# A change to a kernel

A Trainium2 kernel in raw Bass. Each change is traced through the code before it is run; then its result is given, and at the end why.

## The inputs

From the reference program:

~~~python
D_MODEL = 1024
BATCH = 1
SEQ = 1024
DEPTH = 1
HEAD_DIM = 64
N_SB_HEADS = 6
DIL_GROUPS = ((128, 1), (512, 4), (2048, 16))
HG = 2
N_DIL_HEADS = HG * len(DIL_GROUPS)
N_X_HEADS = 4
N_MEM = 256
D_FF = 2816
N_BUCKETS = 32
MAX_DISTANCE = 2048
Q_BLOCK = 128
EPS = 1e-6
N_BRANCH = 3
SB_W = N_SB_HEADS * HEAD_DIM
DIL_W = N_DIL_HEADS * HEAD_DIM
DIL_OUT_W = HG * HEAD_DIM
X_W = N_X_HEADS * HEAD_DIM
IN_COLS = 3 * SB_W + 3 * DIL_W + X_W + N_BRANCH * D_MODEL
kernel_name = "hybrid_gated_stickbreak_dilated_memory_macaron"
_drawn_inputs = setup_inputs
def setup_inputs(seed: int = 0) -> dict:
    key = jax.random.key(seed)
    ks = jax.random.split(key, 24)
    f32 = jnp.float32
    def w(k, shape, fan_in, mult=1.0):
        return jax.random.normal(k, shape, f32) * (mult * fan_in ** -0.5)
    def gain(k, shape):
        return 1.0 + 0.05 * jax.random.normal(k, shape, f32)
    return {
        "x": jax.random.normal(ks[0], (BATCH, SEQ, D_MODEL), f32),
        "mem": jax.random.normal(ks[1], (BATCH, N_MEM, D_MODEL), f32),
        "rel_bias": 0.2 * jax.random.normal(ks[2], (N_BUCKETS, N_DIL_HEADS), f32),
        "ffn1_norm": gain(ks[3], (DEPTH, D_MODEL)),
        "ffn1_w_gu": w(ks[4], (DEPTH, D_MODEL, 2 * D_FF), D_MODEL),
        "ffn1_w_down": w(ks[5], (DEPTH, D_FF, D_MODEL), D_FF),
        "mix_norm": gain(ks[6], (DEPTH, D_MODEL)),
        "mem_norm": gain(ks[7], (DEPTH, D_MODEL)),
        "w_in": w(ks[8], (DEPTH, D_MODEL, IN_COLS), D_MODEL),
        "w_mem_kv": w(ks[9], (DEPTH, D_MODEL, 2 * X_W), D_MODEL),
        "dil_q_gain": gain(ks[10], (DEPTH, HEAD_DIM)),
        "dil_k_gain": gain(ks[11], (DEPTH, HEAD_DIM)),
        "x_q_gain": gain(ks[12], (DEPTH, HEAD_DIM)),
        "x_k_gain": gain(ks[13], (DEPTH, HEAD_DIM)),
        "w_br_sb": w(ks[14], (DEPTH, SB_W, D_MODEL), SB_W),
        "w_br_dil": w(ks[15], (DEPTH, DIL_OUT_W, D_MODEL), DIL_OUT_W),
        "w_br_x": w(ks[16], (DEPTH, X_W, D_MODEL), X_W),
        "w_out": w(ks[17], (DEPTH, D_MODEL, D_MODEL), D_MODEL),
        "ffn2_norm": gain(ks[18], (DEPTH, D_MODEL)),
        "ffn2_w_gu": w(ks[19], (DEPTH, D_MODEL, 2 * D_FF), D_MODEL),
        "ffn2_w_down": w(ks[20], (DEPTH, D_FF, D_MODEL), D_FF),
    }
def setup_inputs(seed=0):
    import zlib
    import numpy as np
    out = dict(_drawn_inputs(seed))
    spreads = {}
    factors = {'rel_bias': 26.037,
     'ffn1_norm': 2.728,
     'mem_norm': 8.0,
     'dil_q_gain': 8.0,
     'dil_k_gain': 8.0,
     'x_q_gain': 8.0,
     'x_k_gain': 8.0,
     'ffn2_norm': 3.089}
    for name, (base, spread) in spreads.items():
        noise = np.random.default_rng([zlib.crc32(name.encode()), seed]).standard_normal(out[name].shape)
        drawn = base * np.exp(spread * noise) if base else spread * noise
        out[name] = jnp.asarray(drawn.astype(out[name].dtype))
    for name, factor in factors.items():
        out[name] = (out[name] * factor).astype(out[name].dtype)
    return out
~~~

## The kernel

This version passes the check below. Parts that the changes do not touch are left out, as marked.

~~~python
from contextlib import ExitStack
import numpy as np
import concourse.bass as bass
from concourse import mybir
P = 128
D = 1024
S = 1024
DT = D // P
FF = 2816
FT = FF // P
MEM = 256
MB = MEM // P
# ... lines 13 to 15 left out
EPS = 1e-6
NEG = -1e30
GT = 2
NGRP = FT // GT
# ... lines 20 to 29 stand in the diff
U_OUT = U_MERGE + 4 * DT
U_FFN2 = U_OUT + DT
UNITS = U_FFN2 + FFN_UNITS
BR = (HS * HD + 2 * HD + HX * HD) // P
BR_OF = ((0, 3), (3, 4), (4, 6))
# ... lines 35 to 37 left out
TOE = 1408
TOE_KINDS = ((2, 0, 8, 256, 0), (1, 0, 8, 256, 256), (1, -4, 8, 256, 512), (1, 4, 8, 256, 768), (0, 128, 1, 384, 1024))
BIAS_AT = ((0, 0, P), (1, P, P), (2, 2 * P, P), (0, 3 * P, P), (3, 4 * P, P), (1, 5 * P, P), (4, 6 * P, 2 * P))
BIAS_W = 8 * P
# ... lines 42 to 49 left out
PR_SB, PR_QX, PR_DIL = 4, 13, 15
PR_BESIDE = PR_SB + 3
def count_before(kinds, n):
    return sum(k in kinds for k, _ in PROJ[:n])
# ... lines 54 to 60 stand in the diff
    return proj_pair(n) if n >= PR_BESIDE else 3 if n < PR_SB else 2
SB_BESIDE = {PR_BESIDE + 3 * pair + i: 16 * pair + 5 * i for pair in range(2) for i in range(3)}
SB_BESIDE.update({PR_QX: 32, PR_QX + 1: 39, PR_DIL: 46})
K_TILES = (0, 2, 4, 6, 7, 8)
# ... lines 65 to 73 left out
def layer(nc, x, mem, weights, gains, head_gains, rel_bias, consts, onehot, out):
    ctx = ExitStack()
    with ctx:
        base = -(-nc.sbuf_base // 64) * 64
        def at(name, off, shape, dt=F32):
            return nc.alloc_sbuf_tensor_at(name, shape, dt, offset=base + off)
        def sem(name):
            return ctx.enter_context(nc.semaphore(name))
        K = 1024
        XT = 0
        HH, HL = 32 * K, 64 * K
        RAW = 96 * K
        WH, WL = RAW + 4 * K * NRAW, RAW + 4 * K * (NRAW + NW)
        MISC = WL + 4 * K * NW
        AR = MISC + 7936
        xT = at("xT", XT, [P, DT, S])
        h_hi = at("h_hi", HH, [P, DT, S], F32R)
        h_lo = at("h_lo", HL, [P, DT, S], F32R)
        raw = at("raw", RAW, [P, NRAW, 1024])
        w_hi = at("w_hi", WH, [P, NW, 8, P], F32R)
        w_lo = at("w_lo", WL, [P, NW, 8, P], F32R)
        cst = at("cst", MISC, [P, 7, P])
        ident, _, _, ones, head_ones, causal, neg_mask = (cst[:, i, :] for i in range(7))
        mkT = at("mkT", MISC + 3584, [P, 2, MEM])
        mv = at("mv", MISC + 3584 + 2048, [P, MB, MEM])
        sm = MISC + 3584 + 4096
        g32 = at("g32", sm, [P, 4, DT])
        small = at("small", sm + 128, [P, 22])
# ... lines 102 to 115 stand in the diff
        a_lo = at("a_lo", AR + 16 * K, [P, 2 * GT, S], F32R)
        silu = at("silu", AR + 32 * K, [P, 2, S])
        glu = at("glu", AR + 40 * K, [P, 2, S])
# ... lines 119 to 125 stand in the diff
        o_x = at("o_x", AR + 16 * K, [P, 2, S])
        sb_q = at("sb_q", AR + 24 * K, [P, 2, S])
        sb_k = at("sb_k", AR + 32 * K, [P, 2, S])
# ... lines 129 to 140 left out
        bias = at("bias", AR + 36 * K, [P, 2, BIAS_W])
# ... lines 142 to 163 left out
        ps = ctx.enter_context(nc.psum_tensor("ps", [P, 4, 1024], F32))
        x_keep = nc.dram_tensor("x_keep", (P, DT * S), F32, kind="Internal").ap()
        toe_row = nc.dram_tensor("toe_row", (2, TOE), F32, kind="Internal").ap()
        toe_keep = nc.dram_tensor("toe_keep", (2, P, TOE), F32, kind="Internal").ap()
# ... lines 168 to 174 stand in the diff
        raw_in = [sem(f"raw_in{i}") for i in range(NRAW)]
        hi_done, split_done, unit_done = sem("hi_done"), sem("split_done"), sem("unit_done")
        toe_done, toe_kept, toe_out, toe_spread = sem("toe_done"), sem("toe_kept"), sem("toe_out"), sem("toe_spread")
        bias_in = [sem("bias_in0"), sem("bias_in1")]
        m_ss_done, m_rs_done, m_scaled = sem("m_ss_done"), sem("m_rs_done"), sem("m_scaled")
        m_turned, mT_done, mT_hi_done, mT_split = sem("m_turned"), sem("mT_done"), sem("mT_hi_done"), sem("mT_split")
        x_turned, xT_done = sem("x_turned"), sem("xT_done")
        sq_done, acc_done, ss_done = sem("sq_done"), sem("acc_done"), sem("ss_done")
        ln_done, rstd_done, newton = sem("ln_done"), sem("rstd_done"), sem("newton")
        h_hi_done, h_ready = sem("h_hi_done"), sem("h_ready")
        gate_scaled, up_scaled, silu_done = sem("gate_scaled"), sem("up_scaled"), sem("silu_done")
        glu_done, a_hi_done, a_ready = sem("glu_done"), sem("a_hi_done"), sem("a_ready")
        down_done, down_added = sem("down_done"), sem("down_added")
        pr_copied, pr_sq_done = sem("pr_copied"), sem("pr_sq_done")
        pr_aux, pr_ln, pr_rstd, pr_newton, pr_final = (sem(f"pr_{n}") for n in ("aux", "ln", "rstd", "newton", "final"))
        x_kept, x_back_in = sem("x_kept"), sem("x_back_in")
        sb_z, sb_abs, sb_exp, sb_ln = sem("sb_z"), sem("sb_abs"), sem("sb_exp"), sem("sb_ln")
        sb_soft, sb_sp_ready, sb_sum_ready = sem("sb_soft"), sem("sb_sp_ready"), sem("sb_sum_ready")
        tri_ready, sb_sum_hi, sb_sum_split, sb_sp_hi, sb_sp_split = (
            sem(n) for n in ("tri_ready", "sb_sum_hi", "sb_sum_split", "sb_sp_hi", "sb_sp_split"))
        sb_cum, sb_a_ready, sb_av, sb_o = sem("sb_cum"), sem("sb_a_ready"), sem("sb_av"), sem("sb_o")
# ... lines 196 to 209 left out
        def after(eng, s, value):
            if not isinstance(value, int) or value > 0:
                eng.wait_ge(s, value)
        def at_turn(k, i, step=BODY):
            return k if i is None else step * i + k
# ... lines 215 to 260 left out
            return d_st[:, kind, i // 8, head, c:c + 1]
        block = ctx.enter_context(nc.Block())
        @block.sync
# ... lines 264 to 277 stand in the diff
                    sp.dma_start(raw[:, r, :], weights[bass.ds(NRAW * i + r, 1)].rearrange("a p n -> p (a n)")
                                 ).then_inc(raw_in[r], 16)
            for m in range(DT):
                sp.wait_ge(y_ready, m + 1)
                sp.dma_start(out[:, m * P:(m + 1) * P].rearrange("(b p) c -> p b c", p=P),
                             y_nat[:, :, m * P:(m + 1) * P]).then_inc(y_out, 16)
            sp.wait_ge(y_out, 16 * DT)
# ... lines 285 to 326 left out
        def _(act):
            def split_hi(k, i=None):
                if i is None and k >= UNITS:
                    return
                act.wait_ge(raw_in[k % NRAW], 16 * (at_turn(k // NRAW, i, BODY // NRAW) + 1))
                after(act, unit_done, at_turn(k, i) - NW + 1)
                nc.scalar.activation(w_hi[:, k % NW].rearrange("p a b -> p (a b)"), raw[:, k % NRAW, :],
                                     ACT.Copy).then_inc(hi_done, 1)
            def square(r, k):
                if k > 2:
                    act.wait_ge(acc_done, 7 * r + k - 2)
                nc.scalar.activation(sq[:, k % 2, :] if k else acc[:], xT[:, k, :], ACT.Square).then_inc(sq_done, 1)
            def gain_hi(k, gain):
                nc.scalar.activation(h_hi[:, k, :], xT[:, k, :], ACT.Copy, scale=g32[:, gain, k:k + 1]).then_inc(h_hi_done, 1)
            def rstd(r):
                act.wait_ge(ss_done, r + 1)
                nc.scalar.activation(rB[:], ps[:, 3, :], ACT.Ln, bias=eps_d[:, 0:1]).then_inc(ln_done, 1)
                act.wait_ge(ln_done, r + 1)
                nc.scalar.activation(rB[:], rB[:], ACT.Exp, scale=-0.5).then_inc(rstd_done, 1)
                act.wait_ge(rstd_done, 2 * r + 1)
# ... lines 347 to 359 stand in the diff
                        for q in range(GT):
                            ffn_tile(k + 2 * q, t0 + GT * (1 + half) + q, i)
                        for q in range(GT):
                            split_hi(k + 2 * GT + q + AHEAD, i)
                for q in range(GT - 1):
                    split_hi(u0 + FFN_UNITS - GT + q + AHEAD)
            def proj_square(n):
                kind, w = PROJ[n]
                pr_sq, pr_rs, pr_vT = pr_mem if n < PR_SB else pr_x
                if kind == "norm":
                    act.wait_ge(pr_copied, n + 1)
                    after(act, pr_final, aux_before(n))
                    nc.scalar.activation(pr_sq[:, 0:w], proj_dest(n), ACT.Square).then_inc(pr_sq_done, 1)
            def proj_rstd(n):
                kind, w = PROJ[n]
                pr_sq, pr_rs, pr_vT = pr_mem if n < PR_SB else pr_x
                if kind == "norm":
                    i = count_before(("norm",), n)
                    act.wait_ge(pr_aux, aux_before(n) + 1)
                    nc.scalar.activation(pr_rs[:, 0:w], ps[:, aux_pair(n), 0:w], ACT.Ln, bias=eps_h[:, 0:1]).then_inc(pr_ln, 1)
                    act.wait_ge(pr_ln, i + 1)
                    nc.scalar.activation(pr_rs[:, 0:w], pr_rs[:, 0:w], ACT.Exp, scale=-0.5).then_inc(pr_rstd, 1)
                    act.wait_ge(pr_rstd, 2 * i + 1)
                    nc.scalar.activation(pr_sq[:, 0:w], pr_rs[:, 0:w], ACT.Square).then_inc(pr_rstd, 1)
            def projections(n0, n1):
                for n in range(n0, n1):
                    split_hi(proj_unit(n) + AHEAD)
                    if n > n0:
                        proj_rstd(n - 1)
# ... lines 389 to 431 stand in the diff
            rstd(1)
            def load_bias(hh):
                for kind, c, w in BIAS_AT:
                    src = bass.AP(toe_keep.tensor, hh * P * TOE + TOE_KINDS[kind][4] + P - 1, [[TOE - 1, P], [1, w]])
                    act.dma_start(bias[:, hh, c:c + w], src).then_inc(bias_in[hh], 16)
# ... lines 437 to 441 left out
            def sb_explog(s):
# ... lines 443 to 449 left out
                nc.scalar.activation(sb_l[:, s % 2, a:], sb_l[:, s % 2, a:], ACT.Exp, scale=-1.0).then_inc(sb_exp, 1)
                act.wait_ge(sb_exp, s + 1)
                nc.scalar.activation(sb_l[:, s % 2, a:], sb_l[:, s % 2, a:], ACT.Ln, bias=1.0).then_inc(sb_ln, 1)
# ... lines 453 to 543 left out
        def _(dve):
            def split_lo(k, i=None):
                if i is None and k >= UNITS:
                    return
                dve.wait_ge(hi_done, at_turn(k, i) + 1)
                nc.vector.tensor_tensor(w_lo[:, k % NW].rearrange("p a b -> p (a b)"), raw[:, k % NRAW, :],
                                        w_hi[:, k % NW].rearrange("p a b -> p (a b)").bitcast(F32),
                                        ALU.subtract).then_inc(split_done, 1)
            def gain_lo(r, k, gain):
                dve.wait_ge(h_hi_done, DT * r + k + 1)
                nc.vector.scalar_tensor_tensor(out=h_lo[:, k, :], in0=xT[:, k, :], scalar=g32[:, gain, k:k + 1],
                                               in1=h_hi[:, k, :].bitcast(F32), op0=ALU.mult, op1=ALU.subtract
                                               ).then_inc(h_ready, 1)
            def newton_rstd(r):
                dve.wait_ge(rstd_done, 2 * r + 2)
                nc.vector.scalar_tensor_tensor(out=sq[:, 0, :], in0=ps[:, 3, :], scalar=D * EPS, in1=sq[:, 0, :],
                                               op0=ALU.add, op1=ALU.mult).then_inc(newton, 1)
                dve.wait_ge(newton, 3 * r + 1)
                nc.vector.tensor_scalar(sq[:, 0, :], sq[:, 0, :], -0.5, 1.5, ALU.mult, ALU.add).then_inc(newton, 1)
# ... lines 563 to 579 stand in the diff
                dve.wait_ge(glu_done, count + 1)
                nc.vector.tensor_copy(a_hi[:, slot, :], glu[:, t % 2, :]).then_inc(a_hi_done, 1)
                if between:
                    between()
                dve.wait_ge(a_hi_done, count + 1)
                nc.vector.tensor_tensor(a_lo[:, slot, :], glu[:, t % 2, :], a_hi[:, slot, :].bitcast(F32),
                                        ALU.subtract).then_inc(a_ready, 1)
            def add_tile(g, k, m, i=None):
                if m < DT - 1:
                    dve.wait_ge(down_done, at_turn((DT - 1) * g + m + 1, i, 2 * (DT - 1)))
                else:
                    dve.wait_ge(unit_done, at_turn(k + 1, i))
                nc.vector.tensor_tensor(xT[:, m, :], xT[:, m, :], ps[:, 2 + m % 2, :], ALU.add).then_inc(down_added, 1)
            def add_down(g, k, m0=0, i=None, finish=None):
                for m in range(m0, DT):
                    if m == 2:
                        split_lo(k - 1 + AHEAD, i)
                    add_tile(g, k, m, i)
                    if finish:
                        finish(m)
# ... lines 600 to 607 stand in the diff
                        g, last = g0 + half, k + 3 * GT - 1
                        for q in range(GT):
                            glu_tile(k + 2 * q + 1, t0 + GT * (1 + half) + q, GT * (1 - half) + q, i,
                                     (lambda: add_tile(g, last, 0, i)) if q == GT - 1 else None)
                        add_down(g, last, 1, i)
                add_down(g0 + NGRP - 1, u0 + FFN_UNITS - 1, finish=finish)
            def proj_copy(n):
                kind, w = PROJ[n]
                pr_sq, pr_rs, pr_vT = pr_mem if n < PR_SB else pr_x
                dve.wait_ge(unit_done, proj_unit(n) + 1)
                src = ps[:, proj_pair(n), 0:w]
                if kind == "turn":
                    after(dve, pr_aux, aux_before(n))
                to = pr_vT[:, 0:w] if kind == "turn" else proj_dest(n)
                if is_residue(n):
                    nc.vector.tensor_tensor(in_slots(to), by_residue(src), by_residue(rB[:]), ALU.mult).then_inc(pr_copied, 1)
                elif n < PR_SB:
                    nc.vector.tensor_copy(to, src).then_inc(pr_copied, 1)
                elif kind == "copy" and (n - PR_SB) % 3 == 0:
                    nc.vector.scalar_tensor_tensor(out=to, in0=src, scalar=HD ** -0.5, in1=rB[:],
                                                   op0=ALU.mult, op1=ALU.mult).then_inc(pr_copied, 1)
                else:
                    nc.vector.tensor_tensor(to, src, rB[:], ALU.mult).then_inc(pr_copied, 1)
            def proj_final(n):
# ... lines 632 to 635 left out
                if kind == "norm":
                    dve.wait_ge(pr_rstd, 2 * i + 2)
                    nc.vector.scalar_tensor_tensor(out=pr_sq[:, 0:w], in0=src, scalar=HD * EPS, in1=pr_sq[:, 0:w],
                                                   op0=ALU.add, op1=ALU.mult).then_inc(pr_newton, 1)
                    c = proj_gain(n)
                    nc.vector.scalar_tensor_tensor(out=proj_dest(n), in0=proj_dest(n), scalar=hg[:, c:c + 1],
                                                   in1=pr_rs[:, 0:w], op0=ALU.mult, op1=ALU.mult).then_inc(pr_newton, 1)
                    dve.wait_ge(pr_newton, 3 * i + 2)
                    nc.vector.tensor_scalar(pr_sq[:, 0:w], pr_sq[:, 0:w], -0.5, 1.5, ALU.mult, ALU.add).then_inc(pr_newton, 1)
                    dve.wait_ge(pr_newton, 3 * i + 3)
                    nc.vector.tensor_tensor(proj_dest(n), proj_dest(n), pr_sq[:, 0:w], ALU.mult).then_inc(pr_final, 1)
                elif kind == "turn":
                    dve.wait_ge(pr_aux, a + 1)
                    nc.vector.tensor_copy(proj_dest(n), src.rearrange("p (b c) -> p b c", c=P)).then_inc(pr_final, 1)
# ... lines 650 to 656 left out
            nc.vector.memset(eps_d[:], D * EPS).then_inc(consts_ready, 1)
            nc.vector.memset(eps_h[:], HD * EPS).then_inc(consts_ready, 1)
            nc.vector.memset(rel[32:33, :], -NEG).then_inc(consts_ready, 1)
            dve.wait_ge(rel_in, 16)
# ... lines 661 to 700 stand in the diff
                z = ps[:, 0, :].rearrange("p (b m) -> p b m", b=4)
                dve.wait_ge(xa_z, n + 1)
                after(dve, xa_prob, n)
# ... lines 704 to 706 left out
                nc.vector.tensor_tensor(x_p[:], z, x_max[:].unsqueeze(2).to_broadcast([P, 4, MEM]),
                                        ALU.subtract).then_inc(xa_sub, 1)
            def x_divide(n):
# ... lines 710 to 714 left out
                nc.vector.tensor_tensor(x_p[:], x_p[:], x_rden[:].unsqueeze(2).to_broadcast([P, 4, MEM]),
                                        ALU.mult).then_inc(xa_prob, 1)
# ... lines 717 to 859 left out
            for m in range(DT):
                split_lo(U_OUT + m + AHEAD)
                dve.wait_ge(unit_done, U_OUT + m + 1)
                nc.vector.tensor_tensor(xT[:, m, :], x_back[:, m, :], ps[:, 2 + m % 2, :], ALU.add).then_inc(x_added, 1)
# ... lines 864 to 868 left out
        def _(pe):
            def mm(o, a, b, start, stop):
                return pe.matmul(o, a, b, start=start, stop=stop, skip_group_check=True)
            def product(pair, slot, hi, lo, width, tiles=DT, w0=0, there=None, k0=0, k1=None):
                halves = [(c, min(c + 512, width)) for c in range(0, width, 512)]
                for k in range(k0, tiles if k1 is None else k1):
                    if there:
                        there(k)
                    first, final = k == 0, k == tiles - 1
                    for c, d in halves:
                        mm(ps[:, pair, c:d], w_hi[:, slot, w0 + k, :], hi(k)[:, c:d], first, False)
                        mm(ps[:, pair, c:d], w_hi[:, slot, w0 + k, :], lo(k)[:, c:d], False, False)
                    for c, d in halves:
                        last = mm(ps[:, pair, c:d], w_lo[:, slot, w0 + k, :], hi(k)[:, c:d], False, final)
                return last
            def hh(k):
# ... lines 885 to 897 stand in the diff
                for m in range(DT):
                    pair = 2 + m % 2
                    if m >= 2 or i is None:
                        pe.wait_ge(down_added, at_turn(DT * g, i, 2 * DT) + m - 1)
# ... lines 902 to 910 left out
                    else:
                        last.then_inc(unit_done, GT)
                    if finish:
# ... lines 914 to 922 stand in the diff
                        for q in range(GT):
                            gate_up(k + 2 * q, t0 + GT * (1 + half) + q, i)
                        down(g0 + half, k + 2 * GT, GT * half, i)
                down(g0 + NGRP - 1, u0 + FFN_UNITS - GT, 0, finish=finish)
# ... lines 927 to 933 stand in the diff
                    pe.wait_ge(x_added, DT)
                for c in (0, 512):
                    last = mm(ps[:, 3, c:c + 512], ones, acc[:, c:c + 512], True, True)
                last.then_inc(ss_done, 1)
            def proj(n, hi, lo, there=None, k0=0, k1=DT):
                kind, w = PROJ[n]
                if k0 == 0:
                    pe.wait_ge(split_done, proj_unit(n) + 1)
                    if n < PR_BESIDE:
                        after(pe, pr_copied, n if n < PR_SB else n - 1)
                    else:
                        before = n if n <= PR_DIL else n - 1
                        pe.wait_ge(pr_copied, before)
                        pe.wait_ge(pr_final, aux_before(before))
                last = product(proj_pair(n), proj_unit(n) % NW, hi, lo, w, there=there, k0=k0, k1=k1)
                if k1 == DT:
                    last.then_inc(unit_done, 1)
            def proj_aux(n):
                kind, w = PROJ[n]
                pr_sq, pr_rs, pr_vT = pr_mem if n < PR_SB else pr_x
                i, a, to = count_before(("norm",), n), aux_before(n), aux_pair(n)
                if kind == "norm":
                    pe.wait_ge(pr_sq_done, i + 1)
                elif kind == "turn":
                    pe.wait_ge(pr_copied, n + 1)
                if kind != "copy":
                    after(pe, pr_final, a)
                if kind == "norm":
                    for c in range(0, w, 512):
                        d = min(w, c + 512)
                        last = mm(ps[:, to, c:d], head_ones, pr_sq[:, c:d], True, True)
                    last.then_inc(pr_aux, 1)
                elif kind == "turn":
                    for b in range(w // P):
                        last = pe.transpose(ps[:, to, b * P:(b + 1) * P], pr_vT[:, b * P:(b + 1) * P], ident)
                    last.then_inc(pr_aux, 1)
            def projections(n0, n1, hi, lo, there=None):
                for n in range(n0, n1):
                    proj(n, hi, lo, there if n == n0 else None)
                    if n == n0:
                        norm_sum(1)
# ... lines 975 to 1008 stand in the diff
                after(pe, sb_a_ready, s - 1)
                for c, d in bank_pieces(j * P, S):
                    last = mm(ps[:, s % 2, c:d], sb_k[r:r + HD, buf, j * P:(j + 1) * P], sb_q[r:r + HD, buf, c:d], True, False)
                last.then_inc(sb_z, 1)
            def sb_cumulate(s):
# ... lines 1014 to 1026 left out
                mm(ps[:, s % 2, j * P:(j + 1) * P], ident, neg_mask, False, True).then_inc(sb_cum, 1)
# ... lines 1028 to 1048 left out
            for s in range(48):
                products, aux_of = beside_products(s), beside_sb(s, 5)
                if products:
                    n, k0, k1 = products
# ... lines 1053 to 1145 left out
            for m in range(DT):
# ... lines 1147 to 1159 left out
                for b in range(3):
# ... lines 1161 to 1164 left out
                    k0, k1 = BR_OF[b]
# ... lines 1166 to 1187 left out
    exact, last, farthest = 16, 31, 2048
# ... lines 1189 to 1207 left out
def column_units(w, tiles):
    n = w.shape[0] // P
    return [w[:, c * P:(c + 1) * P].reshape(n, P, P).transpose(1, 0, 2).reshape(P, n * P) for c in tiles]
def swiglu_units(w_gu, w_down):
    def gu(g):
        return column_units(w_gu, [c for t in range(GT * g, GT * g + GT) for c in (t, FT + t)])
    def down(g):
        return [w_down[f * P:(f + 1) * P] for f in range(GT * g, GT * g + GT)]
    units = gu(0)
    for g in range(1, NGRP):
# ... lines 1218 to 1224 stand in the diff
        units += column_units(w_in, [20 + b * DT + m for b in range(3)])
        units += [np.pad(column_units(w_br, [m])[0], ((0, 0), (0, (DT - BR) * P)))]
    units += column_units(w_out, range(DT)) + swiglu_units(f2_gu, f2_down)
    return np.ascontiguousarray(np.stack(units))
_ORDER = ["x", "mem", "weights", "gains", "head_gains", "rel_bias", "consts", "onehot"]
def kernel(**inputs):
# ... lines 1231 to 1234 left out
    arrays = {
# ... lines 1236 to 1240 left out
        "head_gains": np.stack([np.tile(a[n][0], 2) for n in ("dil_q_gain", "dil_k_gain", "x_q_gain", "x_k_gain")], axis=1),
# ... lines 1242 to 1252 left out
~~~

## The check

Each version is built for the chip and then run in the instruction-level simulator with its race detector on. The run must end, and the outputs must be finite and agree with the reference within bounds. A version can fail by a data race, a semaphore race, a deadlock, NaN or inf, wrong values, a read of memory that it has not written, or a refusal by the build. The simulator fills memory that was never written with NaN and refuses most reads of bytes that still belong to an earlier tile.

## Change 1, to the kernel above

~~~diff
--- before.py
+++ after.py
@@ -20,10 +20,11 @@
 NRAW, NW = 2, 3
 AHEAD = 2
 BODY = 6 * GT
-U_MEM = 0
-U_FFN1 = U_MEM + 4
+U_MEM = (2, 3, 5, 7)
+U_FIRST = ((0, 1), (4, 6))
+U_LOOP1 = 8
 FFN_UNITS = 3 * FT
-U_SB = U_FFN1 + FFN_UNITS
+U_SB = len(U_MEM) + FFN_UNITS
 U_QX = U_SB + 9
 U_DIL = U_QX + 2
 U_MERGE = U_DIL + 9
@@ -54,7 +55,7 @@
 def aux_before(n):
     return count_before(("norm", "turn"), n)
 def proj_unit(n):
-    return U_MEM + n if n < PR_SB else U_SB + n - PR_SB
+    return U_MEM[n] if n < PR_SB else U_SB + n - PR_SB
 def proj_pair(n):
     return 2 if n < PR_SB else n % 2 if n < PR_BESIDE else 3 if n < PR_DIL else 3 - (n - PR_DIL) % 2
 def aux_pair(n):
@@ -102,14 +103,14 @@
         hg, m_ss, m_rs, x_max, x_den, x_rden = (small[:, i:i + w] for i, w in ((0, 4), (4, MB), (6, MB), (8, 4), (12, 4), (16, 4)))
         eps_d, eps_h = (small[:, i:i + 1] for i in range(20, 22))
         x_nat = at("x_nat", HH, [P, DT, 8, P])
-        g_raw = at("g_raw", AR + 50 * K, [P, 4, DT])
-        hg_raw = at("hg_raw", AR + 50 * K + 128, [P, 4])
-        m_nat = at("m_nat", HL, [P, MB, D])
-        m_sq = at("m_sq", HL + 8 * K, [P, D])
-        mT = at("mT", HL + 12 * K, [P, DT, MEM])
+        g_raw = at("g_raw", AR, [P, 4, DT])
+        hg_raw = at("hg_raw", AR + 128, [P, 4])
+        m_nat = at("m_nat", AR + 8 * K, [P, MB, D])
+        m_sq = at("m_sq", AR + 44 * K, [P, D])
+        mT = at("mT", AR + 24 * K, [P, DT, MEM])
         oh = at("oh", AR + 32 * K, [33, TOE])
-        mT_hi = at("mT_hi", AR, [P, DT, MEM], F32R)
-        mT_lo = at("mT_lo", AR + 8 * K, [P, DT, MEM], F32R)
+        mT_hi = at("mT_hi", AR + 48 * K, [P, DT, MEM], F32R)
+        mT_lo = at("mT_lo", AR + 24 * K, [P, DT, MEM], F32R)
         rel = at("rel", AR + 16 * K, [33, 6])
         toe = at("toe", AR + 17 * K, [2, TOE])
         a_hi = at("a_hi", AR, [P, 2 * GT, S], F32R)
@@ -119,7 +120,7 @@
         sq = at("sq", AR + 56 * K, [P, 2, S])
         acc = at("acc", AR + 64 * K, [P, S])
         rB = at("rB", AR + 68 * K, [P, S])
-        pr_mem = [at(f"pr_mem{i}", AR + (46 + i) * K, [P, MEM]) for i in range(3)]
+        pr_mem = [at(f"pr_mem{i}", AR + (4 + i) * K, [P, MEM]) for i in range(3)]
         pr_x = [at(f"pr_x{i}", AR + (56 + 4 * i) * K, [P, S]) for i in range(3)]
         o_sb = at("o_sb", AR, [P, 3, S])
         o_dil = at("o_dil", AR + 12 * K, [P, S])
@@ -168,7 +169,7 @@
         d_st_keep = nc.dram_tensor("d_st_keep", (2, 2, S), F32, kind="Internal").ap()
         d_f_keep = nc.dram_tensor("d_f_keep", (2, 2, S), F32, kind="Internal").ap()
         x_in = [sem(f"x_in{i}") for i in range(8)]
-        mem_in, cst_in, gain_in, hgain_in = sem("mem_in"), sem("cst_in"), sem("gain_in"), sem("hgain_in")
+        mem_in, ident_in, cst_in, gain_in, hgain_in = (sem(n) for n in ("mem_in", "ident_in", "cst_in", "gain_in", "hgain_in"))
         onehot_in, rel_in = sem("onehot_in"), sem("rel_in")
         consts_ready = sem("consts_ready")
         gains_ready = sem("gains_ready")
@@ -264,14 +265,15 @@
         def _(sp):
             sp.dma_start(rel[0:32, :], rel_bias).then_inc(rel_in, 16)
             sp.dma_start(oh[:], onehot).then_inc(onehot_in, 16)
-            sp.dma_start(m_nat[:], mem.rearrange("(b p) d -> p b d", p=P)).then_inc(mem_in, 16)
-            sp.dma_start(cst[:], consts).then_inc(cst_in, 16)
-            sp.dma_start(hg_raw[:], head_gains).then_inc(hgain_in, 16)
+            sp.dma_start(ident, consts[:, 0, :]).then_inc(ident_in, 16)
             sp.dma_start(g_raw[:], gains).then_inc(gain_in, 16)
-            for r in range(NRAW):
-                sp.dma_start(raw[:, r, :], weights[r]).then_inc(raw_in[r], 16)
             for k in range(DT):
                 sp.dma_start(x_nat[:, k], x[:, k * P:(k + 1) * P].rearrange("(b p) c -> p b c", p=P)).then_inc(x_in[k], 16)
+                if k < NRAW:
+                    sp.dma_start(raw[:, k, :], weights[k]).then_inc(raw_in[k], 16)
+            sp.dma_start(m_nat[:], mem.rearrange("(b p) d -> p b d", p=P)).then_inc(mem_in, 16)
+            sp.dma_start(cst[:, 1:7, :], consts[:, 1:7, :]).then_inc(cst_in, 16)
+            sp.dma_start(hg_raw[:], head_gains).then_inc(hgain_in, 16)
             with sp.Fori(1, UNITS // NRAW) as i:
                 for r in range(NRAW):
                     sp.wait_ge(split_done, NRAW * i + r - NRAW + 1)
@@ -347,13 +349,16 @@
                 nc.scalar.activation(sq[:, 0, :], rB[:], ACT.Square).then_inc(rstd_done, 1)
             def ffn_tile(k, t, i=None):
                 split_hi(k + AHEAD, i)
+                silu_tile(t, i)
+                split_hi(k + 1 + AHEAD, i)
+            def silu_tile(t, i=None):
                 act.wait_ge(gate_scaled, at_turn(t, i, 2 * GT) + 1)
                 nc.scalar.activation(silu[:, t % 2, :], silu[:, t % 2, :], ACT.Silu).then_inc(silu_done, 1)
-                split_hi(k + 1 + AHEAD, i)
             def ffn(f, u0):
                 t0, u1 = FT * f, u0 + 2 * GT
-                for q in range(GT):
-                    ffn_tile(u0 + 2 * q, t0 + q)
+                if f:
+                    for q in range(GT):
+                        ffn_tile(u0 + 2 * q, t0 + q)
                 with act.Fori(0, (NGRP - 1) // 2) as i:
                     for half in range(2):
                         k = u1 + 3 * GT * half
@@ -389,43 +394,57 @@
                     proj_square(n)
                 proj_rstd(n1 - 1)
             act.preload_act_table_set("natural_log_exp_and_others")
-            act.wait_ge(mem_in, 16)
-            for b in range(MB):
-                if b:
-                    act.wait_ge(m_ss_done, b)
+            def memory_square(b):
+                act.wait_ge(mem_in, 16)
+                after(act, m_ss_done, b)
                 nc.scalar.activation(m_sq[:], m_nat[:, b, :], ACT.Square, accum_out=m_ss[:, b:b + 1]).then_inc(m_ss_done, 1)
-            act.wait_ge(m_ss_done, MB)
-            act.wait_ge(consts_ready, 2)
-            nc.scalar.activation(m_rs[:], m_ss[:], ACT.Ln, bias=eps_d[:, 0:1]).then_inc(m_rs_done, 1)
-            act.wait_ge(m_rs_done, 1)
-            nc.scalar.activation(m_rs[:], m_rs[:], ACT.Exp, scale=-0.5).then_inc(m_rs_done, 1)
             split_hi(0)
-            split_hi(1)
+            act.wait_ge(gains_ready, 1)
+            for k in range(DT):
+                act.wait_ge(xT_done, k + 1)
+                gain_hi(k, 0)
+                square(0, k)
+                if k == 0:
+                    split_hi(1)
+                if k == 1:
+                    act.wait_ge(toe_kept, 2)
+                    act.dma_start(toe_row[:, :], toe[:, :]).then_inc(toe_out, 16)
+                if k in (4, 5):
+                    memory_square(k - 4)
+                if k == 5:
+                    act.wait_ge(m_ss_done, MB)
+                    act.wait_ge(consts_ready, 2)
+                    nc.scalar.activation(m_rs[:], m_ss[:], ACT.Ln, bias=eps_d[:, 0:1]).then_inc(m_rs_done, 1)
+                    act.wait_ge(m_rs_done, 1)
+                    nc.scalar.activation(m_rs[:], m_rs[:], ACT.Exp, scale=-0.5).then_inc(m_rs_done, 1)
+            split_hi(2)
             for k in range(DT):
                 act.wait_ge(mT_done, k + 1)
                 nc.scalar.activation(mT_hi[:, k, :], mT[:, k, :], ACT.Copy).then_inc(mT_hi_done, 1)
-            act.wait_ge(toe_kept, 2)
-            act.dma_start(toe_row[:, :], toe[:, :]).then_inc(toe_out, 16)
-            for n in range(PR_SB):
-                proj_square(n)
-                split_hi(n + AHEAD)
-                for k in (2 * n, 2 * n + 1):
-                    act.wait_ge(xT_done, k + 1)
-                    gain_hi(k, 0)
-                proj_rstd(n)
-                for k in (2 * n, 2 * n + 1):
-                    square(0, k)
+            split_hi(3)
             rstd(0)
             act.wait_ge(toe_out, 16)
             for hh in range(2):
                 act.dma_start(toe_keep[hh], toe_row[hh:hh + 1, :].to_broadcast([P, TOE])).then_inc(toe_spread, 16)
-            ffn(0, U_FFN1)
+            proj_square(0)
+            split_hi(4)
+            proj_rstd(0)
+            proj_square(1)
+            split_hi(5)
+            proj_rstd(1)
+            silu_tile(0)
+            split_hi(6)
+            split_hi(7)
+            split_hi(8)
+            silu_tile(1)
+            split_hi(9)
+            ffn(0, U_LOOP1 - 2 * GT)
             act.preload_act_table_set("natural_log_exp_and_others")
             for k in range(DT):
                 act.wait_ge(down_added, DT * (NGRP - 1) + k + 1)
                 gain_hi(k, 1)
                 square(1, k)
-            split_hi(U_FFN1 + FFN_UNITS - 1 + AHEAD)
+            split_hi(U_SB - 1 + AHEAD)
             act.wait_ge(h_ready, 16)
             act.wait_ge(sq_done, 16)
             act.dma_start(x_keep[:, :], xT[:, :, :].rearrange("p k s -> p (k s)")).then_inc(x_kept, 16)
@@ -563,17 +582,25 @@
                 dve.wait_ge(newton, 3 * r + 2)
                 nc.vector.tensor_tensor(rB[:], rB[:], sq[:, 0, :], ALU.mult).then_inc(newton, 1)
                 dve.wait_ge(newton, 3 * r + 3)
-            def glu_tile(k, t, slot, i=None, between=None):
-                split_lo(k - 1 + AHEAD, i)
+            def gate_scale(k, t, i=None):
                 count = at_turn(t, i, 2 * GT)
-                dve.wait_ge(unit_done, at_turn(k, i))
+                dve.wait_ge(unit_done, at_turn(k, i) + 1)
                 after(dve, glu_done, count - 1)
                 nc.vector.tensor_tensor(silu[:, t % 2, :], ps[:, 0, :], rB[:], ALU.mult).then_inc(gate_scaled, 1)
-                split_lo(k + AHEAD, i)
+            def up_scale(k, t, i=None):
+                count = at_turn(t, i, 2 * GT)
                 dve.wait_ge(unit_done, at_turn(k, i) + 1)
                 after(dve, a_ready, count - 1)
                 nc.vector.scalar_tensor_tensor(out=glu[:, t % 2, :], in0=ps[:, 1, :], scalar=0.5, in1=rB[:],
                                                op0=ALU.mult, op1=ALU.mult).then_inc(up_scaled, 1)
+            def glu_tile(k, t, slot, i=None, between=None):
+                split_lo(k - 1 + AHEAD, i)
+                gate_scale(k - 1, t, i)
+                split_lo(k + AHEAD, i)
+                up_scale(k, t, i)
+                glu_product(t, slot, i, between)
+            def glu_product(t, slot, i=None, between=None):
+                count = at_turn(t, i, 2 * GT)
                 dve.wait_ge(silu_done, count + 1)
                 dve.wait_ge(up_scaled, count + 1)
                 nc.vector.tensor_tensor(glu[:, t % 2, :], glu[:, t % 2, :], silu[:, t % 2, :], ALU.mult).then_inc(glu_done, 1)
@@ -600,8 +627,9 @@
                 split_lo(k + AHEAD, i)
             def ffn(f, u0, finish=None):
                 t0, g0, u1 = FT * f, NGRP * f, u0 + 2 * GT
-                for q in range(GT):
-                    glu_tile(u0 + 2 * q + 1, t0 + q, q)
+                if f:
+                    for q in range(GT):
+                        glu_tile(u0 + 2 * q + 1, t0 + q, q)
                 with dve.Fori(0, (NGRP - 1) // 2) as i:
                     for half in range(2):
                         k = u1 + 3 * GT * half
@@ -661,40 +689,64 @@
             nc.vector.tensor_scalar(rel[0:32, :], rel[0:32, :], -1.0, None, ALU.mult).then_inc(consts_ready, 1)
             dve.wait_ge(gain_in, 16)
             nc.vector.tensor_scalar(g32[:], g_raw[:], float(D) ** 0.5, None, ALU.mult).then_inc(gains_ready, 1)
+            dve.wait_ge(gains_ready, 1)
+            def take_x(k):
+                dve.wait_ge(x_turned, k + 1)
+                nc.vector.tensor_copy(xT[:, k, :], ps[:, 1 if k == 0 else 2 + k % 2, :]).then_inc(xT_done, 1)
+            take_x(0)
+            dve.wait_ge(toe_done, 1)
+            nc.vector.tensor_copy(toe[:, 1024:TOE], ps[0:2, 3, 0:TOE - 1024]).then_inc(toe_kept, 1)
+            nc.vector.tensor_copy(toe[:, 0:1024], ps[0:2, 2, :]).then_inc(toe_kept, 1)
+            split_lo(0)
+            for k in range(DT):
+                if k + 1 < DT:
+                    take_x(k + 1)
+                gain_lo(0, k, 0)
+                if k == 0:
+                    split_lo(1)
+                if k == 5:
+                    dve.wait_ge(m_rs_done, 2)
+                    for b in range(MB):
+                        nc.vector.tensor_scalar(m_nat[:, b, :], m_nat[:, b, :], m_rs[:, b:b + 1], None, ALU.mult).then_inc(m_scaled, 1)
+            split_lo(2)
+            for k in range(DT):
+                dve.wait_ge(m_turned, k // 4 + 1)
+                nc.vector.tensor_scalar(mT[:, k, :], ps[:, 2 + k // 4, (k % 4) * MEM:(k % 4 + 1) * MEM],
+                                        g32[:, 3, k:k + 1], None, ALU.mult).then_inc(mT_done, 1)
+            for k in range(DT):
+                dve.wait_ge(mT_hi_done, k + 1)
+                nc.vector.tensor_tensor(mT_lo[:, k, :], mT[:, k, :], mT_hi[:, k, :].bitcast(F32),
+                                        ALU.subtract).then_inc(mT_split, 1)
+            split_lo(3)
             dve.wait_ge(hgain_in, 16)
             nc.vector.tensor_scalar(hg[:, 0:1], hg_raw[:, 0:1], -1.0, None, ALU.mult).then_inc(gains_ready, 1)
             nc.vector.tensor_scalar(hg[:, 1:2], hg_raw[:, 1:2], 8.0, None, ALU.mult).then_inc(gains_ready, 1)
             nc.vector.tensor_scalar(hg[:, 2:3], hg_raw[:, 2:3], 1.0, None, ALU.mult).then_inc(gains_ready, 1)
             nc.vector.tensor_scalar(hg[:, 3:4], hg_raw[:, 3:4], 8.0, None, ALU.mult).then_inc(gains_ready, 1)
             dve.wait_ge(gains_ready, 5)
-            dve.wait_ge(m_rs_done, 2)
-            for b in range(MB):
-                nc.vector.tensor_scalar(m_nat[:, b, :], m_nat[:, b, :], m_rs[:, b:b + 1], None, ALU.mult).then_inc(m_scaled, 1)
-            dve.wait_ge(toe_done, 1)
-            nc.vector.tensor_copy(toe[:, 0:1024], ps[0:2, 2, :]).then_inc(toe_kept, 1)
-            nc.vector.tensor_copy(toe[:, 1024:TOE], ps[0:2, 3, 0:TOE - 1024]).then_inc(toe_kept, 1)
-            for k in range(DT):
-                dve.wait_ge(m_turned, k // 4 + 1)
-                nc.vector.tensor_scalar(mT[:, k, :], ps[:, k // 4, (k % 4) * MEM:(k % 4 + 1) * MEM],
-                                        g32[:, 3, k:k + 1], None, ALU.mult).then_inc(mT_done, 1)
-            split_lo(0)
-            split_lo(1)
-            for k in range(DT):
-                dve.wait_ge(mT_hi_done, k + 1)
-                nc.vector.tensor_tensor(mT_lo[:, k, :], mT[:, k, :], mT_hi[:, k, :].bitcast(F32),
-                                        ALU.subtract).then_inc(mT_split, 1)
-            for n in range(PR_SB):
-                proj_copy(n)
-                for k in (2 * n, 2 * n + 1):
-                    dve.wait_ge(x_turned, k + 1)
-                    nc.vector.tensor_copy(xT[:, k, :], ps[:, k % 2, :]).then_inc(xT_done, 1)
-                split_lo(n + AHEAD)
-                for k in (2 * n, 2 * n + 1):
-                    gain_lo(0, k, 0)
-                proj_final(n)
+            proj_copy(0)
             newton_rstd(0)
             dve.wait_ge(toe_out, 16)
-            ffn(0, U_FFN1, lambda m: gain_lo(1, m - 1, 1) if m else None)
+            proj_copy(1)
+            gate_scale(U_FIRST[0][0], 0)
+            split_lo(4)
+            proj_final(0)
+            up_scale(U_FIRST[0][1], 0)
+            split_lo(5)
+            proj_final(1)
+            glu_product(0, 0)
+            split_lo(6)
+            gate_scale(U_FIRST[1][0], 1)
+            split_lo(7)
+            proj_copy(2)
+            proj_final(2)
+            split_lo(8)
+            up_scale(U_FIRST[1][1], 1)
+            split_lo(9)
+            proj_copy(3)
+            proj_final(3)
+            glu_product(1, 1)
+            ffn(0, U_LOOP1 - 2 * GT, lambda m: gain_lo(1, m - 1, 1) if m else None)
             gain_lo(1, DT - 1, 1)
             newton_rstd(1)
             def x_subtract(n):
@@ -885,13 +937,15 @@
                 return h_hi[:, k, :]
             def hl(k):
                 return h_lo[:, k, :]
+            def gate_or_up(part, k, t, i=None, there=None):
+                pe.wait_ge(split_done, at_turn(k, i) + 1)
+                after(pe, (gate_scaled, up_scaled)[part], at_turn(t, i, 2 * GT))
+                product(part, k % NW, hh, hl, S, there=there).then_inc(unit_done, 1)
             def gate_up(k, t, i=None, there=None, between=None):
-                for part in range(2):
-                    pe.wait_ge(split_done, at_turn(k, i) + part + 1)
-                    after(pe, (gate_scaled, up_scaled)[part], at_turn(t, i, 2 * GT))
-                    product(part, (k + part) % NW, hh, hl, S, there=there if part == 0 else None).then_inc(unit_done, 1)
-                    if part == 0 and between:
-                        between()
+                gate_or_up(0, k, t, i, there)
+                if between:
+                    between()
+                gate_or_up(1, k + 1, t, i)
             def down(g, k, slot, i=None, finish=None):
                 pe.wait_ge(split_done, at_turn(k, i) + GT)
                 pe.wait_ge(a_ready, at_turn(GT * g, i, 2 * GT) + GT)
@@ -914,9 +968,10 @@
                         finish(m)
             def ffn(f, u0, r, finish=None):
                 t0, g0, u1 = FT * f, NGRP * f, u0 + 2 * GT
-                gate_up(u0, t0, there=lambda k: pe.wait_ge(h_ready, 8 * r + k + 1), between=lambda: norm_sum(r))
-                for q in range(1, GT):
-                    gate_up(u0 + 2 * q, t0 + q)
+                if f:
+                    gate_up(u0, t0, there=lambda k: pe.wait_ge(h_ready, 8 * r + k + 1), between=lambda: norm_sum(r))
+                    for q in range(1, GT):
+                        gate_up(u0 + 2 * q, t0 + q)
                 with pe.Fori(0, (NGRP - 1) // 2) as i:
                     for half in range(2):
                         k = u1 + 3 * GT * half
@@ -927,7 +982,7 @@
             def norm_sum(r):
                 pe.wait_ge(acc_done, 7 * r + 7)
                 if r == 0:
-                    pe.wait_ge(pr_final, PR_SB)
+                    pe.wait_ge(mT_done, DT)
                 elif r == 1:
                     pe.wait_ge(down_added, DT * NGRP)
                 else:
@@ -975,34 +1030,63 @@
                     else:
                         proj_aux(n - 1)
                 proj_aux(n1 - 1)
+            def turn_x(k):
+                pe.wait_ge(x_in[k], 16)
+                if k == 1:
+                    pe.wait_ge(toe_kept, 1)
+                elif k == 2:
+                    pe.wait_ge(toe_kept, 2)
+                elif k:
+                    pe.wait_ge(xT_done, k - 1)
+                for b in range(8):
+                    last = pe.transpose(ps[:, 1 if k == 0 else 2 + k % 2, b * P:(b + 1) * P], x_nat[:, k, b, :], ident)
+                last.then_inc(x_turned, 1)
+            pe.wait_ge(ident_in, 16)
+            turn_x(0)
             pe.wait_ge(onehot_in, 16)
             pe.wait_ge(consts_ready, 4)
             for g, _, _, w, c in TOE_KINDS:
                 last = mm(ps[0:2, 2 + c // 1024, c % 1024:c % 1024 + w], rel[:, 2 * g:2 * g + 2], oh[:, c:c + w], True, True)
             last.then_inc(toe_done, 1)
-            pe.wait_ge(cst_in, 16)
-            pe.wait_ge(m_scaled, MB)
             for k in range(DT):
-                for b in range(MB):
-                    last = pe.transpose(ps[:, k // 4, (k % 4) * MEM + b * P:(k % 4) * MEM + (b + 1) * P],
-                                        m_nat[:, b, k * P:(k + 1) * P], ident)
-                if k % 4 == 3:
-                    last.then_inc(m_turned, 1)
-            pe.wait_ge(mT_done, DT)
-            pe.wait_ge(toe_kept, 2)
-            for n in range(PR_SB):
+                if k + 1 < DT:
+                    turn_x(k + 1)
+                else:
+                    pe.wait_ge(m_scaled, MB)
+                    pe.wait_ge(xT_done, DT)
+                    for c in range(DT):
+                        for b in range(MB):
+                            last = pe.transpose(ps[:, 2 + c // 4, (c % 4) * MEM + b * P:(c % 4) * MEM + (b + 1) * P],
+                                                m_nat[:, b, c * P:(c + 1) * P], ident)
+                        if c % 4 == 3:
+                            last.then_inc(m_turned, 1)
+                pe.wait_ge(h_ready, k + 1)
+                for part in range(2):
+                    if k == 0:
+                        pe.wait_ge(split_done, part + 1)
+                        if part:
+                            pe.wait_ge(xT_done, 1)
+                    last = product(part, part, hh, hl, S, k0=k, k1=k + 1)
+                    if k == DT - 1:
+                        last.then_inc(unit_done, 1)
+            def memory(n):
                 proj(n, lambda k: mT_hi[:, k, :], lambda k: mT_lo[:, k, :],
                      there=(lambda k: pe.wait_ge(mT_split, k + 1)) if n == 0 else None)
-                for k in (2 * n, 2 * n + 1):
-                    pe.wait_ge(x_in[k], 16)
-                    if k >= 2:
-                        pe.wait_ge(xT_done, k - 1)
-                    for b in range(8):
-                        last = pe.transpose(ps[:, k % 2, b * P:(b + 1) * P], x_nat[:, k, b, :], ident)
-                    last.then_inc(x_turned, 1)
-                proj_aux(n)
-            pe.wait_ge(xT_done, DT)
-            ffn(0, U_FFN1, 0)
+            pe.wait_ge(cst_in, 16)
+            norm_sum(0)
+            memory(0)
+            memory(1)
+            pe.wait_ge(newton, 1)
+            proj_aux(0)
+            gate_or_up(0, U_FIRST[1][0], 1)
+            proj_aux(1)
+            memory(2)
+            proj_aux(2)
+            gate_or_up(1, U_FIRST[1][1], 1)
+            memory(3)
+            proj_aux(3)
+            pe.wait_ge(pr_final, PR_SB)
+            ffn(0, U_LOOP1 - 2 * GT, 0)
             def sb_scores(s):
                 head, j = s // 8, 7 - s % 8
                 r, buf = (head % 2) * HD, (head // 2) % 2
@@ -1218,7 +1302,9 @@
         units += gu(g) + down(g - 1)
     return units + down(NGRP - 1)
 def weight_units(w_mem_kv, f1_gu, f1_down, w_in, w_br, w_out, f2_gu, f2_down):
-    units = column_units(w_mem_kv, range(4)) + swiglu_units(f1_gu, f1_down)
+    units, mem_units = swiglu_units(f1_gu, f1_down), column_units(w_mem_kv, range(len(U_MEM)))
+    for at, unit in zip(U_MEM, mem_units):
+        units.insert(at, unit)
     units += column_units(w_in, [q + 3 * i for q in range(3) for i in range(3)])
     units += column_units(w_in, [18, 19] + list(range(9, 18)))
     for m in range(DT):
~~~

### Trace

**1. The hunks in order.**
- Unit constants: `U_MEM=(2,3,5,7)`, `U_FIRST=((0,1),(4,6))`, `U_LOOP1=8`.
- `proj_unit` indexes `U_MEM`.
- Addresses relative to AR: g_raw 0, hg_raw +128 B, m_nat 8–16K, m_sq 44–48K, mT and mT_lo 24–32K, mT_hi 48–56K, pr_mem 4–7K.
- New semaphore `ident_in`.
- SP: new DMA order, with cst split in two.
- ACT: `silu_tile` split out, prologue interleaved.
- DVE: `gate_scale`, `up_scale`, `glu_product`, new prologue.
- PE: `gate_or_up`, `turn_x`, per-k first products, `memory`; `norm_sum(0)` waits on mT_done.
- Host: the memory units are inserted among the FFN units.

**2. Does the host order match the indices?** `gu(0)` gives g0,u0,g1,u1. Inserts at 2,3,5,7 give g0,u0,M0,M1,g1,M2,u1,M3, and gu(1) starts at 8. `U_FIRST` and `U_MEM` agree. U_SB = 4+66 = 70, as before, and `ffn(0, 4)` gives u1=8. PE finishes units 0,1 (k=7), then M0, M1, 4, M2, 6, M3: the order in which `unit_done` counts.

**3. Start of PE.** `turn_x(0)` waits ident_in and x_in[0], and writes pair 1. The toe products write pairs 2 and 3. DVE copies the pair 3 part first (toe_kept 1), then pair 2 (toe_kept 2). `turn_x(1)` writes pair 3 after toe_kept 1, and `turn_x(2)` writes pair 2 after toe_kept 2. `turn_x(3)` writes pair 3 after xT_done 2, which is the read of x1. `turn_x(7)` waits xT_done 6, the read of x5 from pair 3. All of these match.

Part 1 at k=0 writes pair 1, where x0 was. `pe.wait_ge(xT_done, 1)` stands before it. Its start flag is set at k=0 only. Pairs 0 and 1 each hold their own banks, so the transposes into pairs 2 and 3 do not clear their bits; the Trainium skill's PSUM page bounds the clear to the output's own 2 KiB bank.

**4. Can the x loop lock?** DVE trip k: `take_x(k+1)`, `gain_lo(0,k)`. PE trip k: `turn_x(k+1)` (xT_done k), then h_ready k+1. At k=0 DVE needs x_turned 2, and PE gives it after toe_kept 1. `split_lo(1)` follows `gain_lo(0,0)`, and ACT issues `split_hi(1)` in its trip 0. At k=3 PE needs xT_done 3, supplied in DVE trip 1. At k=5 DVE waits m_rs_done 2. ACT reaches it after `gain_hi(5)`, which needs xT_done 6 from DVE trip 4, and mem_in, a DMA without waits. At k=7 PE waits m_scaled 2 and xT_done 8, both earlier in DVE than any need for the k=7 product. The accumulation that gives acc_done is in left-out lines; ACT's waits on it are unchanged. No cycle.

**5. x_nat under h_hi.** Both put tile k at HH+4K·k. `gain_hi(k)` waits xT_done k+1, hence x_turned k+1, so the transposes have read it. m_nat no longer lies in h_lo, so `gain_lo` writes a free area.

**6. Memory rows.** The m_nat squares wait m_ss_done between them, and DVE scales after m_rs_done 2. PE transposes into pairs 2 and 3 after xT_done 8. Each mT tile waits m_turned 1 or 2.

Is mT_lo over mT a hazard? DVE writes tile k after mT_hi_done k+1, so ACT has read it; input and output are the same elements at equal offsets. PE waits mT_split k+1 for each tile. Closed.

**7. Pair 3 after that.** `norm_sum(0)` waits acc_done 7 and mT_done 8, and cst_in 16 covers `ones`. M0 writes pair 2, also after mT_done 8. `proj_aux(0)` writes pair 3 after newton 1. That increment is on the DVE instruction reading `ps[:, 3, :]`, itself after ACT's Ln through rstd_done 2. `proj_aux(1)` waits pr_final 1, 2 waits 2, 3 waits 3. M1 waits pr_copied 1, M2 waits 2, M3 waits 3. These suit kinds norm, norm, turn, turn; the PROJ line is left out, but the old wait on pr_final 4 and the mkT and mv shapes fit this.

**8. The interleaved middle, by counts.**
- ACT `split_hi(3)` needs unit_done 1: given at PE k=7. DVE `split_lo(3)` then gives split_done 4, and `proj_copy(0)` gives pr_copied 1, so M1 runs.
- ACT rstd(0), toe_out 16, `proj_square(0)`, `split_hi(4)` (unit_done 2; raw after split_done 3), then pr_aux 1.
- DVE newton, `proj_copy(1)` (unit_done 4), `gate_scale(0,0)` (gate_scaled 1), `split_lo(4)`, `proj_final(0)`.
- ACT `proj_square(1)` has pr_copied 2 and pr_final 1; `split_hi(5)` needs unit_done 3; DVE `up_scale(1,0)` and `split_lo(5)` follow.
- PE `gate_or_up(0,4,1)`: split_done 5 and gate_scaled 1, both there. Then `proj_aux(1)`, which feeds `proj_rstd(1)` and `proj_final(1)`.
- ACT `silu_tile(0)`, then `split_hi(6)` (unit_done 4, split_done 5), `split_hi(7)` (unit_done 5, split_done 6).
- PE M2: split_done 6, pr_copied 2, giving unit_done 6, so `split_hi(8)` (split_done 7) passes. DVE: `split_lo(6)`, `gate_scale(4,1)`, `split_lo(7)`, `proj_copy(2)`, `proj_final(2)`, `split_lo(8)`.
- PE unit 6: split_done 7, up_scaled 1; unit_done 7 frees `split_hi(9)` (split_done 8). M3 needs split_done 8 and pr_copied 3.

Both sides have split units 0–9, and the loop's first is 8+AHEAD=10. No missing or doubled unit, and no cycle.

**9. Does silu[0] meet oh?** silu is 32–40K and oh 32–37.5K. DVE has waited toe_done 1, so PE's reads are over. glu[1] over m_sq (44–48K) comes after m_rs_done.

**10. a_hi and a_lo over the new places.** Slot 0 of a_hi covers g_raw and hg_raw, read by DVE with gains_ready 5 waited. Slot 0 of a_lo (16–20K) covers rel and part of toe; slot 1 (20–24K) the rest. `dve.wait_ge(toe_out, 16)` comes before both. Slot 1 of a_hi is 4–8K, exactly pr_mem. Is pr_mem still in use at `glu_product(1, 1)`? `proj_final(3)` waits pr_aux 4, so the last transposes of pr_vT are done, and the norm users ended before pr_final 2, which PE waited before pr_aux 3. Slots 2 and 3 of a_lo cover mT_lo; the first write is in the loop, after `proj_copy(3)` saw unit_done 8. m_nat under a_hi slots 2 and 3 was read before m_turned 2.

**11. Helpers.** `gate_scale(k-1)` waits unit_done k, the old number. `gate_or_up(1, k+1)` waits split_done k+2 and uses slot (k+1)%NW, the old ones. Loop entry needs gate_scaled 2 and up_scaled 2, both supplied. `pe.wait_ge(pr_final, PR_SB)` clears pair 3, and pair 2 through pr_copied 4, for `down`.

**12. Constants.** `ident` is written by its own DMA, and `cst[:, 1:7, :]` by the other. PE waits ident_in first and cst_in before `ones` and `head_ones`. Some other readers of cst are in left-out lines; cst_in still covers planes 1–6.

**13. Weighing.** No fault was found. The riskiest new access is the a_hi slot 1 write over pr_mem, closed by `dve.wait_ge(pr_aux, a + 1)` in `proj_final(3)`. Next is part 1's product over x0 in pair 1, closed by `pe.wait_ge(xT_done, 1)`. What doubt remains lies in left-out lines. The forecast is a pass.

Verdict before the run: it passes the check (chance of passing: 88 in 100).

### Result

The version passed the check. It also gave the right result on a Trainium2 chip.

## Why change 1 passed

A near version failed with a data race:

~~~text
RaceCondition: Single-core race (core 0)
WRITE(a_hi_71) without proper synchronization with prior op READ(pr_mem2_80) which is PE instruction #380, but this WRITE is only synchronized with PE instructions through #379.
Prior Instruction I-4452 :  PE Matmult wait:S[pr_final]>=3 out=[dt.float32@ps_set+3072:[[4096, 128], [1, 128]]] in=[dt.float32@cst_55_set:[[896, 128], [1, 128]], dt.float32@pr_mem2_80_set:[[256, 128], [1, 128]]] start_tensor_calc=True stop_tensor_calc=True is_transpose=True tile_size=(128, 128) tile_position=(0, 0) 
[cut]
~~~

From that version to this one:

~~~diff
--- before.py
+++ after.py
@@ -745,6 +745,6 @@
             split_lo(9)
             proj_copy(3)
+            proj_final(3)
             glu_product(1, 1)
-            proj_final(3)
             ffn(0, U_LOOP1 - 2 * GT, lambda m: gain_lo(1, m - 1, 1) if m else None)
             gain_lo(1, DT - 1, 1)
~~~

The change moves `pr_mem` to `AR + (4 + i) * K`, 4K to 7K, inside slot 1 of `a_hi` (4K to 8K from AR). The easiest place to break is therefore the first write of that slot, the `tensor_copy` to `a_hi[:, slot, :]` in `glu_product(1, 1)`, against PE's last transposes of `pr_vT`, which is `pr_mem2`, in `proj_aux(3)`. The write's own waits, on `silu_done`, `up_scaled` and `glu_done`, say nothing about `proj_aux(3)`. What orders them is `proj_final(3)` standing before it: its `dve.wait_ge(pr_aux, a + 1)` is met only by the increment on the last of those transposes.

The near version had the two calls in the other order. Its message names exactly this pair: WRITE(a_hi_71) against READ(pr_mem2_80) by PE #380, a transpose with wait `pr_final` >= 3, synchronized only through #379. #380 writes at `ps_set+3072`, column 0 of pair 3, so it is the first transpose of `proj_aux(3)` (`b` = 0). #379, through which the write was synchronized, is then the PE instruction before it, which fits the `unit_done` wait in `proj_copy(3)`. The increment of `pr_aux` stands on the last transpose of the loop. Moving `proj_final(3)` up supplies the missing wait. The rule, that a write over another tensor's bytes must be synchronized with their last read on another engine, comes from the message; the overlap comes from the code.

The trace in hindsight. The forecast was right. Step 10 decided it: it found `a_hi` slot 1 over `pr_mem` and closed it with `dve.wait_ge(pr_aux, a + 1)` in `proj_final(3)`, the line whose place the near version had wrong. The addresses and the unit, split and `pr_final` counts of steps 2 to 8 hold on recount. One phrase is loose: step 10 calls slot 1 of `a_hi`, 4K to 8K, "exactly pr_mem", while `pr_mem` fills only 4K to 7K, as step 1 says; the conclusion does not depend on it. Step 7 rested on the omitted `PROJ` line for the kinds norm, norm, turn, turn; the message's transpose of `pr_mem2` waiting for `pr_final` 3 fits that. Step 4 rested on omitted accumulation lines and step 12 on omitted readers of `cst`; the pass settles both for the simulator, and the chip run gave the right result too.

To carry over. When scratch buffers move under a tensor that another phase writes, list the last reader of each scratch buffer on every engine and find, in the writer's own stream before its first write, a wait that can be met only after that reader's completion. Where calls are interleaved by hand, check that the call holding this wait comes before the write.
